# A change to a kernel

A Trainium2 kernel in raw Bass. Each change is traced through the code before it is run; then its result is given, and at the end why.

## The inputs

From the reference program:

~~~python
D_MODEL = 1024
BATCH = 1
SEQ = 256
DEPTH = 2
CHUNK = 64
N_MIXERS = 2
MIX_WIDTH = D_MODEL // 2
SGU_CHUNK = 128
SGU_HEADS = 4
SGU_HEAD_DIM = MIX_WIDTH // SGU_HEADS
CONV_WIDTH = 3
N_MEM = 256
XA_HEADS = 4
XA_HEAD_DIM = MIX_WIDTH // XA_HEADS
N_EXPERTS = 16
N_GROUPS = 4
GROUP_SIZE = N_EXPERTS // N_GROUPS
TOP_K = 2
D_EXPERT = D_MODEL // 2
N_A = (DEPTH + 1) // 2
N_B = DEPTH // 2
ALPHA = (2 * DEPTH) ** 0.25
BETA = (8 * DEPTH) ** -0.25
LN_EPS = 1e-5
H_A = 8
NOPE = 64
ROPE_D = 32
V_A = 64
Q_LORA = 256
KV_LORA = 128
W_A = H_A * V_A
H_B = 8
HD_B = 64
W_B = H_B * HD_B
H_C = 8
HD_C = 64
W_C = H_C * HD_C
DECAY_LORA = 64
AAA_LORA = 64
MV_LORA = 32
SHIFT_COLS = 3 * W_C + DECAY_LORA + AAA_LORA
ROPE_THETA = 10000.0
Q_BLOCK = 128
RWKV_DECAY_SCALE = 0.606531
GN_EPS = 64e-5
EPS = 1e-6
NEG_INF = -1e30
IN_SIZES = (Q_LORA, KV_LORA, ROPE_D, W_A,
            W_B, W_B, W_B, H_B, W_B,
            SHIFT_COLS, W_C,
            3 * D_MODEL)
IN_COLS = sum(IN_SIZES)
def setup_inputs(seed=0):
    out = dict(first_inputs(seed))
    for name, value in second_inputs(seed + 1).items():
        if name != "x":
            out[name + "_2"] = value
    return out
def setup_inputs(seed=0):
    import zlib
    import numpy as np
    out = dict(_drawn_inputs(seed))
    spreads = {}
    factors = {'sgu_ln_g': 3.352,
     'sgu_b': 2.82,
     'mla_qa_g_2': 8.0,
     'mla_kva_g_2': 8.0,
     'mla_q_g_2': 8.0,
     'mla_knope_g_2': 8.0,
     'mla_krope_g_2': 8.0,
     'fox_q_g_2': 8.0,
     'fox_k_g_2': 8.0,
     'rwkv_k_k_2': 4.502,
     'rwkv_lnx_g_2': 6.327,
     'rwkv_lnx_b_2': 6.379}
    for name, (base, spread) in spreads.items():
        noise = np.random.default_rng([zlib.crc32(name.encode()), seed]).standard_normal(out[name].shape)
        drawn = base * np.exp(spread * noise) if base else spread * noise
        out[name] = __import__('jax').numpy.asarray(drawn.astype(out[name].dtype))
    for name, factor in factors.items():
        out[name] = (out[name] * factor).astype(out[name].dtype)
    return out
~~~

## The kernel

This version passes the check below. Parts that the changes do not touch are left out, as marked.

~~~python
import concourse.bass as bass
from concourse import mybir
from contextlib import ExitStack
P = 128
T = 256
TT = T // P
D = 1024
KD = D // P
MIX = 512
KM = MIX // P
NHX = 4
XSCALE = P ** -0.5
NE, NG, GS = 16, 4, 4
F = 512
DEPTH = 2
ALPHA = (2 * DEPTH) ** 0.25
LN_EPS, RMS_EPS, GN_EPS = 1e-5, 1e-6, 64e-5
NH = 8
HC = 64
NOPE, ROPE, QK = 64, 32, 96
HALF = ROPE // 2
FOXK = 66
LAT = 416
CH = 64
DECAY = -0.606531
SLOT = 4096
RING = 4
PER_EXPERT = 3
EPB = 4
NDB = 5
LOADS_FIRST = [[SLOT] * 7, [SLOT] * 8]
LOADS_SECOND = ([KD * LAT, SLOT, 1536, 1024, SLOT, SLOT, SLOT, SLOT, SLOT, SLOT, SLOT, KD * P] + [SLOT] * 12)
C_ID, C_STRICT, C_INCL, C_BLOCK, C_TRI, C_ONES, C_ALPHA, C_LEV = [P * n for n in range(8)]
LEVELS = 6
C_CAUSAL = C_LEV + LEVELS * P
C_SCAN = C_CAUSAL + 3 * P
C_SGU = C_SCAN + 4 * P
C_COS = C_SGU + P
C_SIN = C_COS + TT * HALF
C_SEL = C_SIN + TT * HALF
C_TIE = C_SEL + 4 * NH
NCONST = C_TIE + GS * GS
CP_CONV = 0
CP_LAYER = 13 + 6 * 4
NCOLP = 12 + DEPTH * CP_LAYER
W0, A0, KK, KA, RK, V0 = range(6)
R_SGUG, R_SGUB, R_SGUBIAS, R_RB = 0, MIX, 2 * MIX, 3 * MIX
NROWA = R_RB + NE
ROWS = {}
NROWS = 0
# ... lines 51 to 54 left out
def two_blocks(nc, x0, x0T, memT0, sguT, wfirst0, wfirst1, wmoe, wsecond, wff, lora, rw, consts, colp, rowa, lnrows, rows2, out):
    f32 = mybir.dt.float32
    ALU = mybir.AluOpType
    ACT = mybir.ActivationFunctionType
    AX = mybir.AxisListType.X
    MUL, ADD, SUB, MAX, MIN = ALU.mult, ALU.add, ALU.subtract, ALU.max, ALU.min
    ctx = ExitStack()
    with ctx:
        def sb(name, n):
            return ctx.enter_context(nc.sbuf_tensor(name, [P, n], f32))[:, :]
        semaphores = {}
        def sem(name):
            if name not in semaphores:
                semaphores[name] = ctx.enter_context(nc.semaphore(name))
            return semaphores[name]
        def v3(ap, a):
            return ap.rearrange("p (a b) -> p a b", a=a)
        def v4(ap, a, b):
            return ap.rearrange("p (a b c) -> p a b c", a=a, b=b)
# ... lines 74 to 79 left out
        rows = sb("rows", NROWS)
        rwt = v3(sb("rwt", KD * NE), KD)
        small = sb("small", 640)
        ARENA = 24200
        arena = sb("arena", ARENA)
        banks = [ctx.enter_context(nc.psum_tensor(f"bank{b}", [P, 512], f32)) for b in range(8)]
        class Carve:
            def __init__(self, at=0):
                self.at = at
            def __call__(self, *shape):
                n = 1
                for s in shape:
                    n *= s
                ap = arena[:, self.at:self.at + n]
                self.at += n
                assert self.at <= ARENA, self.at
                if len(shape) == 2:
                    return v3(ap, shape[0])
                if len(shape) == 3:
                    return v4(ap, shape[0], shape[1])
                return ap
        def bc(ap, *shape):
            return ap.to_broadcast(list(shape))
        def mat(c):
            return cst[:, c:c + P]
        def mat4(c):
            return bc(mat(c).unsqueeze(1), P, 4, P)
        ident = mat(C_ID)
        def per_channel(ap, n):
            return bc(ap.unsqueeze(2), P, ap.shape[1], n)
        def per_column(ap, n):
            return bc(ap.unsqueeze(1), P, n, ap.shape[1])
        S_BN, S_MV, S_VAR, S_RSTD = small[:, 0:24], small[:, 24:28], small[:, 28:60], small[:, 60:92]
        S_MX, S_NM, S_SUM, S_RS = small[:, 92:108], small[:, 108:124], small[:, 124:140], small[:, 140:156]
        S_SC, S_SEL, S_COMB = small[:, 160:192], small[:, 192:224], small[:, 224:256]
        S_GSC, S_GRANK, S_RANK = small[:, 256:264], small[:, 264:272], small[:, 272:304]
        S_BIG, S_BIG2 = small[:, 304:432], small[:, 432:560]
        c1 = Carve()
        memT = c1(KD, T)
        qT, kT = c1(4, T), c1(4, T)
        vmem = c1(TT, MIX)
        catT = c1(KD, T)
        uT = c1(4, T)
        vv = c1(TT, MIX)
        cgT, tmpT = c1(4, T), c1(4, T)
        hpad = c1(4, T + 2)
        sgw = c1(4, P)
        rowa_sb = c1(NROWA)
        xsc, xPT = c1(NHX, TT, T), c1(NHX, TT, T)
        sg, hh = c1(TT, F), c1(TT, F)
        hT = c1(TT, KM, P)
        bgT = uT
        c2 = Carve()
        gates = c2(2, 4, T)
        sh = c2(13, T)
        rlT, klT, vlT = sh[:, 0:4, :], sh[:, 4:8, :], sh[:, 8:12, :]
# ... lines 136 to 141 left out
        base2 = c2.at
        ca = Carve(base2)
        pcol = ca(2, T + 1)
        cnat = ca(TT, LAT)
        dcol = v3(arena[:, ca.at - TT * LAT:ca.at - TT * LAT + 2 * T], 2)
        cT = ca(3, T)
        PT = v3(arena[:, ca.at - 3 * T:ca.at], 2)
        qn, kn = ca(TT, NH, QK), ca(TT, NH, QK)
        vn2 = [ca(TT, NH, HC), ca(TT, NH, HC)]
        qTt, kTt = ca(NH, T), ca(NH, T)
        Pm = ca(NH, 3 * P)
        ffn = ca(3 * TT * NH)
        sq = Pm.rearrange("p a b -> p (a b)")
        sgm = v3(qTt.rearrange("p a b -> p (a b)"), TT)
        cr = Carve(base2)
        t_at = cr.at
        lw, cum, pp, pinv, pex, aa, kk, km, t1 = (cr(4, P) for _ in range(9))
        ci = Carve(t_at)
        Tm, TTm, Xm, Nl = (ci(2, 4, P) for _ in range(4))
        rk = cr(4, P)
        tw = cr(P)
        NTm, MTm, AkT, AbT = (cr(2, 4, P) for _ in range(4))
        Vn, Kn, Rn, Bn, Kp = (cr(MIX) for _ in range(5))
        Hs = cr(2, MIX)
        states = [cr(MIX) for _ in range(3)]
        pcs, pc0 = cr(8), cr(16)
        print("arena", c1.at, ca.at, cr.at)
        def flat2(ap):
            return ap.rearrange("p a b -> p (a b)")
        v_mid = flat2(t1)[0:32, 0:T]
        nuT = v3(arena[:, t_at + 5 * 512:t_at + 7 * 512], 4)
        vdiff = v3(arena[:, t_at:t_at + 2 * 512], 4)
        Wn, mv = flat2(Xm[:, 0, :, :]), flat2(Xm[:, 1, :, :])
        uv, yv = flat2(Nl[:, 0, :, :]), flat2(Nl[:, 1, :, :])
        QT = NTm
        GT = v4(MTm.rearrange("p a b c -> p (a b c)"), 2, NH)
        ysq = flat2(Tm[:, 0, :, :])
        def rowv(name):
            a, n = ROWS[name]
            return rows[:, a:a + n]
        def colv(l, which):
            a = 12 + l * CP_LAYER + 13 + 4 * which
            return col[:, a:a + 4]
        def hc(ap, h):
            return ap[:, h * HC:(h + 1) * HC]
        class Counts:
            def __init__(self, eng, name):
                self.eng, self.step, self.n = eng, sem(name + "_step"), 0
                self.seen, self.sent = {}, {}
                self.last = None
            def take(self, name, n=1):
                self.seen[name] = self.seen.get(name, 0) + n
                self.eng.wait_ge(sem(name), self.seen[name])
            def do(self, ins):
                self.n += 1
                ins.then_inc(self.step, 1)
                self.last = (self.step, self.n)
            def signal(self, ins, name):
                self.sent[name] = self.sent.get(name, 0) + 1
                ins.then_inc(sem(name), 1)
                self.last = (sem(name), self.sent[name])
            def sync(self):
                self.eng.wait_ge(*self.last)
            def chain(self, ins):
                self.do(ins)
                self.sync()
            def full(self, b):
                self.take(f"bank_full{b}")
            def free(self, ins, b):
                self.signal(ins, f"bank_free{b}")
        class TensorCounts(Counts):
            def __init__(self, eng):
                super().__init__(eng, "pe")
                self.uses = [0] * 8
                self.slots = 0
                self.open = False
                self.pending = 0
            def bank(self, b):
                if self.uses[b]:
                    self.eng.wait_ge(sem(f"bank_free{b}"), self.uses[b])
                self.uses[b] += 1
                return banks[b]
            def read(self, *bs):
                for b in bs:
                    if self.uses[b]:
                        self.eng.wait_ge(sem(f"bank_free{b}"), self.uses[b])
            def slot(self, width=SLOT):
                self.close()
                n = self.slots
                self.slots += 1
                self.open = True
                self.eng.wait_ge(sem(f"ring_full{n % RING}"), 16 * (n // RING + 1))
                return ring[:, (n % RING) * SLOT:(n % RING) * SLOT + width]
            def close(self):
                if self.open:
                    self.pending += 1
                    self.open = False
            def mark(self, ins, full):
                if full is not None:
                    ins.then_inc(sem(f"bank_full{full}"), 1)
                elif self.pending:
                    self.pending -= 1
                    ins.then_inc(sem("ring_free"), 1)
            def mm(self, o, lhsT, rhs, start=True, stop=True, full=None, loose=False):
                self.mark(nc.tensor.matmul(o, lhsT, rhs, start=start, stop=stop, skip_group_check=loose), full)
            def tr(self, o, i, full=None):
                self.mark(nc.tensor.transpose(o, i, ident), full)
        block = ctx.enter_context(nc.Block())
        per_body = EPB * PER_EXPERT
        @block.sync
        def _(sp):
            n = 0
            def load(src, width):
                nonlocal n
                if n >= RING:
                    sp.wait_ge(sem("ring_free"), n - RING + 1)
                s = n % RING
                sp.dma_start(ring[:, s * SLOT:s * SLOT + width], src).then_inc(sem(f"ring_full{s}"), 16)
                n += 1
            sp.dma_start(x_nat, x0).then_inc(sem("x_loaded"), 16)
            for i in range(DEPTH):
                at = 0
                for width in LOADS_FIRST[i]:
                    load((wfirst0, wfirst1)[i][:, at:at + width], width)
                    at += width
                with sp.Fori(0, NE // EPB) as j:
                    for s in range(per_body):
                        sp.wait_ge(sem("ring_free"), j * per_body + (n + s - RING + 1))
                        r = (n + s) % RING
                        sp.dma_start(ring[:, r * SLOT:(r + 1) * SLOT],
                                     wmoe[i, j, s, :, :]).then_inc(sem(f"ring_full{r}"), 16)
                n += NE * PER_EXPERT
            for l in range(DEPTH):
                at = 0
# ... lines 276 to 300 left out
        def _(pe_eng):
            pe = TensorCounts(pe_eng)
            mm, tr = pe.mm, pe.tr
            def transpose_tokens(src):
                for g, b in enumerate((0, 5, 1, 6)):
                    tt, half = g // 2, g % 2
                    bank = pe.bank(b)
                    for k in range(4):
                        tr(bank[:, k * P:(k + 1) * P], src[:, tt, (4 * half + k) * P:(4 * half + k + 1) * P],
                           full=b if k == 3 else None)
                pe.read(0, 5, 1, 6)
            def proj_T(w, rhsT, bs, tiles=4):
                for m in range(tiles):
                    b = bs[m // 2]
                    if m % 2 == 0:
                        bank = pe.bank(b)
                    for k in range(KD):
                        end = k == KD - 1 and (m % 2 == 1 or m == tiles - 1)
                        mm(bank[:, (m % 2) * T:(m % 2 + 1) * T], w[:, k, m * P:(m + 1) * P], rhsT[:, k, :],
                           start=k == 0, stop=k == KD - 1, full=b if end else None)
            def proj(w, lT, bs, n=512, kt=KD, at=0):
                for tt in range(TT):
                    bank = pe.bank(bs[tt])
                    for k in range(kt):
                        mm(bank[:, 0:n], lT[:, k, tt * P:(tt + 1) * P], w[:, k, at:at + n], start=k == 0, stop=k == kt - 1,
                           full=bs[tt] if k == kt - 1 else None)
            def wslot():
                return v3(pe.slot(), KD)
            pe_eng.wait_ge(sem("cst_loaded"), 16)
            pe_eng.wait_ge(sem("memT_loaded"), 16)
            pe_eng.wait_ge(sem("xT_loaded"), 16)
            for i in range(DEPTH):
                if i:
# ... lines 334 to 337 left out
                if i == 0:
# ... lines 339 to 343 left out
                    for c in range(TT):
                        bank = pe.bank(c)
                        for h in range(4):
                            mm(bank[:, h * P:(h + 1) * P], vv[:, c, h * P:(h + 1) * P], sgw[:, h, :],
                               full=c if h == 3 else None)
                else:
# ... lines 350 to 379 left out
                transpose_tokens(x_nat)
                if i == 0:
                    pe_eng.wait_ge(sem("par_loaded"), 64)
                bank = pe.bank(5)
                for tt in range(TT):
                    for k in range(KD):
                        mm(bank[:, tt * NE:(tt + 1) * NE], xT[:, k, tt * P:(tt + 1) * P], rwt[:, k, :],
                           start=k == 0, stop=k == KD - 1, full=5 if tt and k == KD - 1 else None)
                pe.read(*range(8))
                for b in range(4):
                    mm(pe.bank(b)[:, :], mat(C_ALPHA), x_nat[:, b // 2, (b % 2) * 512:(b % 2 + 1) * 512], stop=False, loose=True)
                base = pe.slots
                with pe_eng.Fori(0, NE // EPB) as j:
                    def expert_slot(s, kt):
                        n = base + s
                        pe_eng.wait_ge(sem(f"ring_full{n % RING}"), j * (16 * per_body // RING) + 16 * (n // RING + 1))
                        return v3(ring[:, (n % RING) * SLOT:(n % RING + 1) * SLOT], kt)
                    for e in range(EPB):
                        pair = j * (EPB * TT) + (NE * TT * i + TT * e)
                        def gate(tt):
                            pe_eng.wait_ge(sem("silu_done"), pair + tt)
                            for k in range(KD):
                                ins = nc.tensor.matmul(banks[5][:, :], xT[:, k, tt * P:(tt + 1) * P], wg[:, k, :],
                                                       start=k == 0, stop=k == KD - 1)
                            ins.then_inc(sem("gate_full"), 1)
                        def up(tt):
                            pe_eng.wait_ge(sem("h_ready"), pair + tt)
                            for k in range(KD):
                                ins = nc.tensor.matmul(banks[4][:, :], xT[:, k, tt * P:(tt + 1) * P], wu[:, k, :],
                                                       start=k == 0, stop=k == KD - 1)
                            ins.then_inc(sem("up_full"), 1)
                        def turn(tt):
                            pe_eng.wait_ge(sem("h_ready"), pair + (tt + 1))
                            for k in range(KM):
                                ins = nc.tensor.transpose(banks[6 + tt][:, k * P:(k + 1) * P], hh[:, tt, k * P:(k + 1) * P], ident)
                                if k == 0 and tt == 0:
                                    ins.then_inc(sem("ring_free"), 1)
                            ins.then_inc(sem("hT_full"), 1)
                        def down(tt, n):
                            if n == 0:
                                pe_eng.wait_ge(sem("hT_ready"), pair + (tt + 1))
                            for k in range(KM):
                                ins = nc.tensor.matmul(banks[2 * tt + n][:, :], hT[:, tt, k, :], wd[:, k, n * 512:(n + 1) * 512],
                                                       start=False, stop=True, skip_group_check=True)
                                if tt == 0 and n == 0 and k == 0:
                                    ins.then_inc(sem("ring_free"), 1)
                            if tt == 1 and n == 1:
                                ins.then_inc(sem("ring_free"), 1)
                        wg = expert_slot(3 * e, KD)
                        gate(0)
                        wu = expert_slot(3 * e + 1, KD)
                        up(0)
                        gate(1)
                        turn(0)
                        up(1)
                        wd = expert_slot(3 * e + 2, KM)
                        down(0, 0)
                        turn(1)
                        down(0, 1)
                        down(1, 0)
                        down(1, 1)
                pe.slots += NE * PER_EXPERT
            def turn_qk(kdim):
                pe.take("qk_ready")
                for src, bs in ((qn, (0, 1, 5, 6)), (kn, (2, 3, 7, 5))):
                    for g in range(4):
                        tt, hg = g // 2, g % 2
                        bank = pe.bank(bs[g])
                        for h in range(4):
                            tr(bank[0:kdim, h * P:(h + 1) * P], src[:, tt, hg * 4 + h, 0:kdim], full=bs[g] if h == 3 else None)
                pe.read(0, 1, 2, 3, 5, 6, 7)
            def scores(kdim):
                for h in range(NH):
                    b = h % NDB
                    bank = pe.bank(b)
                    mm(bank[:, 0:P], qTt[0:kdim, h, 0:P], kTt[0:kdim, h, 0:P])
                    mm(bank[:, P:3 * P], qTt[0:kdim, h, P:T], kTt[0:kdim, h, :], full=b)
# ... lines 457 to 471 left out
            def merge_values():
                w = v3(pe.slot(), KM)
                pe.read(0, 1, 2, 3)
                for n in range(2):
                    proj(w, oT, (n, 2 + n), kt=KM, at=n * 512)
            def merge_gates():
                for n in range(2):
                    proj(wslot(), xT, (5, 6))
            for l in range(DEPTH):
                pe.take("h_ready2")
                transpose_tokens(y_nat)
                pe_eng.wait_ge(sem("lora_loaded"), 32 * (l + 1))
                proj(v3(pe.slot(KD * LAT), KD), xT, (0, 1), n=LAT)
                bank = pe.bank(4)
# ... lines 486 to 526 left out
                proj_T(wslot(), xT, (5, 6))
                apply(vn2[0])
                proj_T(wslot(), xT, (5, 6))
                proj_T(v3(pe.slot(KD * P), KD), xT, (7,), tiles=1)
                turn_qk(FOXK)
                scores(FOXK)
                merge_values()
                merge_gates()
                apply(vn2[1])
                proj_T(wslot(), xT, (5, 6))
                merge_values()
# ... lines 538 to 660 left out
        def _(act_eng):
            act = Counts(act_eng, "act")
            def copy_out(o, b, bank_ap, func=ACT.Copy):
                act.full(b)
                act.free(nc.scalar.activation(o, bank_ap, func), b)
            def roots(n):
                act.take("var_ready")
                act.signal(nc.scalar.activation(S_VAR[:, 0:n], S_VAR[:, 0:n], ACT.Sqrt), "std_ready")
            def turned_x():
                for g, b in ((1, 5), (3, 6)):
                    copy_out(xT[:, 4:8, (g // 2) * P:(g // 2 + 1) * P], b, v3(banks[b][:, :], 4))
            def two_tiles(dst, b, m, func=ACT.Copy):
                copy_out(dst[:, 2 * m:2 * m + 2, :], b, v3(banks[b][:, :], 2), func)
            for i in range(DEPTH):
                if i:
                    turned_x()
                two_tiles(kT, 5, 1)
                copy_out(vmem[:, 1, :], 6, banks[6][:, :])
                if i == 0:
                    two_tiles(uT, 5, 0, ACT.Gelu)
                    two_tiles(uT, 6, 1, ACT.Gelu)
                    copy_out(vv[:, 0, :], 7, banks[7][:, :], ACT.Gelu)
                    act.full(5)
                    act.free(nc.scalar.activation(vv[:, 1, :], banks[5][:, :], ACT.Gelu), 5)
                    act.sync()
                    act.signal(nc.scalar.activation(S_BIG2[:, 0:1], vv[:, 1, 0:1], ACT.Copy), "gelu_done")
                    roots(2)
                else:
                    two_tiles(bgT, 5, 0)
                    two_tiles(bgT, 6, 1)
                    two_tiles(cgT, 7, 0)
                    two_tiles(cgT, 5, 1)
                    act.sync()
                    act.signal(nc.scalar.activation(S_BIG2[:, 0:1], cgT[:, 3, 0:1], ACT.Copy), "gelu_done")
                for h in range(NHX):
                    act.take("max_ready")
                    for tt in range(TT):
                        ins = nc.scalar.activation(xsc[:, h, tt, :], xsc[:, h, tt, :], ACT.Exp, bias=S_NM[:, h * TT + tt:h * TT + tt + 1],
                                                   scale=XSCALE, accum_out=S_SUM[:, h * TT + tt:h * TT + tt + 1])
                    act.signal(ins, "exp_done")
                for h in range(NHX):
                    b = 5 + h % 3
                    copy_out(xPT[:, h, :, :], b, v3(banks[b][:, :], 2))
                roots(2)
                turned_x()
                act.full(5)
                act.free(nc.scalar.activation(S_SC, banks[5][:, 0:TT * NE], ACT.Sigmoid), 5)
                act.sync()
                act.signal(nc.scalar.activation(S_BIG2[:, 127:128], S_SC[:, 0:1], ACT.Copy), "scores_ready")
                with act_eng.Fori(0, NE // EPB) as j:
                    for e in range(EPB):
                        pair = j * (EPB * TT) + (NE * TT * i + TT * e)
                        for tt in range(TT):
                            act_eng.wait_ge(sem("gate_full"), pair + (tt + 1))
                            nc.scalar.activation(sg[:, tt, :], banks[5][:, :], ACT.Silu).then_inc(sem("silu_done"), 1)
                        for tt in range(TT):
                            act_eng.wait_ge(sem("hT_full"), pair + (tt + 1))
                            nc.scalar.activation(hT[:, tt, :, :], v3(banks[6 + tt][:, :], KM), ACT.Copy).then_inc(sem("hT_ready"), 1)
                roots(2)
            def shifted_in(n):
                for m in range(2):
                    act_shift(5 + m, 2)
            def act_shift(b, tiles):
                if act.sent.get("+shift", 0):
                    act.take("shift_done")
                act.sent["+shift"] = 1
                act.full(b)
                act.free(nc.scalar.activation(pcol[:, 0:tiles, 1:T + 1], v3(banks[b][:, 0:tiles * T], tiles), ACT.Copy), b)
                act.sync()
                act.signal(nc.scalar.activation(S_BIG2[:, 0:1], pcol[:, tiles - 1, T:T + 1], ACT.Copy), "shift_in")
            def silu_gate(g):
                for m in range(2):
                    two_tiles(gates[:, g, :, :], 5 + m, m, ACT.Silu)
            def turned_qk(kdim):
                for dst, g, b in ((qTt, 2, 5), (qTt, 3, 6), (kTt, 2, 7), (kTt, 3, 5)):
                    hg = g % 2
                    copy_out(dst[0:kdim, 4 * hg:4 * hg + 4, P:T], b, v3(banks[b][0:kdim, :], 4))
            def softmax():
                for half in range(2):
                    act.take("max_ready")
                    for h in range(4):
                        for tt in range(TT):
                            at = half * 8 + tt * 4 + h
                            span = Pm[:, half * 4 + h, 0:P] if tt == 0 else Pm[:, half * 4 + h, P:3 * P]
                            ins = nc.scalar.activation(span, span, ACT.Exp, bias=S_NM[:, at:at + 1], accum_out=S_SUM[:, at:at + 1])
                    act.signal(ins, "exp_done")
            def turned_p():
                for h in range(NH):
                    b = 5 + h % 2
                    copy_out(PT[:, h % 2, :], b, banks[b][:, 0:3 * P])
            def merge_sigmoid():
                for n in range(2):
                    for tt in range(TT):
                        copy_out(sgm[:, tt, n * 512:(n + 1) * 512], 5 + tt, banks[5 + tt][:, :], ACT.Sigmoid)
                act.sync()
                act.signal(nc.scalar.activation(S_BIG2[:, 0:1], sgm[:, 1, D - 1:D], ACT.Copy), "sgm_ready")
            for l in range(DEPTH):
                roots(2)
                turned_x()
                silu_gate(0)
                roots(6)
                act.take("gates_neg")
                lfe = ffn[:, TT * NH:2 * TT * NH]
                act.do(nc.scalar.activation(lfe, lfe, ACT.Exp))
                act.sync()
                act.signal(nc.scalar.activation(lfe, lfe, ACT.Ln, bias=1.0), "gates_ln")
                for n in range(2):
                    for tt in range(TT):
                        b = 5 + (2 * n + tt) % 3
                        act.full(b)
                        kv = v3(banks[b][:, :], 4)
                        act.do(nc.scalar.activation(kn[:, tt, 4 * n:4 * n + 4, 0:NOPE], kv[:, :, 0:NOPE], ACT.Copy))
                        act.free(nc.scalar.activation(vn2[0][:, tt, 4 * n:4 * n + 4, :], kv[:, :, NOPE:P], ACT.Copy), b)
                act.sync()
                act.signal(nc.scalar.activation(S_BIG2[:, 0:1], vn2[0][:, 1, 7, 0:1], ACT.Copy), "kv_ready")
                roots(32)
                shifted_in(0)
                shifted_in(1)
                turned_qk(QK)
                softmax()
                for tt in range(TT):
                    copy_out(vn2[1][:, tt, :, :], 5 + tt, v3(banks[5 + tt][:, :], NH))
                silu_gate(1)
                roots(32)
                turned_p()
                shifted_in(2)
                act_shift(7, 1)
                turned_qk(FOXK)
                softmax()
                merge_sigmoid()
                turned_p()
                silu_gate(0)
                merge_sigmoid()
# ... lines 794 to 820 left out
        def _(dve_eng):
            dve = Counts(dve_eng, "dve")
            v = nc.vector
            chain, do, sync = dve.chain, dve.do, dve.sync
            def copy_out(o, b, bank_ap):
                dve.full(b)
                dve.free(v.tensor_copy(o, bank_ap), b)
            def turned_x():
                for g, b in ((0, 0), (2, 1)):
                    copy_out(xT[:, 0:4, (g // 2) * P:(g // 2 + 1) * P], b, v3(banks[b][:, :], 4))
            def roots(n):
                dve.take("std_ready")
                chain(v.reciprocal(S_RSTD[:, 0:n], S_VAR[:, 0:n]))
            def mean_var(src):
                n = src.shape[2] // 512
                for tt in range(TT):
                    for s in range(n):
                        do(v.bn_stats(S_BN[:, (tt * n + s) * 6:(tt * n + s + 1) * 6], src[:, tt, s * 512:(s + 1) * 512]))
                sync()
                for tt in range(TT):
                    do(v.bn_aggr(S_MV[:, 2 * tt:2 * tt + 2], S_BN[:, tt * n * 6:(tt + 1) * n * 6]))
                sync()
                dve.signal(v.tensor_scalar(S_VAR[:, 0:TT], S_MV[:, 1:4:2], LN_EPS, None, ADD), "var_ready")
                roots(TT)
            def layer_norm(src, dst, g, b, end):
                mean_var(src)
                for tt in range(TT):
                    do(v.tensor_scalar(dst[:, tt, :], src[:, tt, :], S_MV[:, 2 * tt:2 * tt + 1], S_RSTD[:, tt:tt + 1], SUB, MUL))
                n = dst.shape[2]
                sync()
                chain(v.tensor_tensor(dst, dst, per_column(g, TT), MUL))
                dve.signal(v.tensor_tensor(dst, dst, per_column(b, TT), ADD), end)
            def two_tiles(dst, b, m):
                copy_out(dst[:, 2 * m:2 * m + 2, :], b, v3(banks[b][:, :], 2))
            dve_eng.wait_ge(sem("cst_loaded"), 16)
            dve_eng.wait_ge(sem("par_loaded"), 64)
            chain(v.tensor_tensor(sgw, sgw, mat4(C_SGU), MUL))
            dve.signal(v.tensor_copy(S_BIG[:, 0:1], sgw[:, 0, 0:1]), "sgu_w_ready")
            for i in range(DEPTH):
# ... lines 860 to 863 left out
                if i == 0:
                    for m in range(2):
                        two_tiles(qT, 2 + m, m)
                    dve.take("gelu_done")
                    layer_norm(vv, vv, rowa_sb[:, R_SGUG:R_SGUG + MIX], rowa_sb[:, R_SGUB:R_SGUB + MIX], "sgu_v_ready")
                    for c in range(TT):
                        dve.full(c)
# ... lines 871 to 874 left out
                else:
                    chain(v.memset(hpad[:, :, 0:2], 0.0))
                    dve.take("gelu_done")
                    for m in range(2):
                        dve.full(m)
                        dve.free(v.tensor_tensor(hpad[:, 2 * m:2 * m + 2, 2:], cgT[:, 2 * m:2 * m + 2, :], v3(banks[m][:, :], 2), MUL), m)
                    for m in range(2):
                        two_tiles(qT, 2 + m, m)
# ... lines 883 to 898 left out
                for h in range(NHX):
                    dve.take("exp_done")
                    chain(v.reciprocal(S_RS[:, 2 * h:2 * h + 2], S_SUM[:, 2 * h:2 * h + 2]))
                    dve.signal(v.tensor_tensor(xsc[:, h, :, :], xsc[:, h, :, :], per_channel(S_RS[:, 2 * h:2 * h + 2], T), MUL), "p_ready")
                for h in range(NHX):
                    copy_out(catT[:, 4 + h, :], 4, banks[4][:, 0:T])
                if i == 0:
                    dve_eng.wait_ge(sem("x_loaded"), 16)
                for n in range(2):
                    for tt in range(TT):
# ... lines 909 to 912 left out
                sync()
                dve_eng.wait_ge(sem("rows_loaded"), 16 * (2 * i + 1))
                layer_norm(y_nat, x_nat, rows[:, 0:D], rows[:, D:2 * D], "x_ready")
                turned_x()
                dve.take("scores_ready")
                sel4 = v3(S_SEL, TT * NG)
                chain(v.tensor_tensor(v3(S_SEL, TT), v3(S_SC, TT), per_column(rowa_sb[:, R_RB:R_RB + NE], TT), ADD))
                pairs = v3(S_BIG[:, 0:48], TT * NG)
                do(v.tensor_tensor(pairs[:, :, 0:3], sel4[:, :, 1:4], bc(sel4[:, :, 0:1], P, TT * NG, 3), ADD))
# ... lines 922 to 924 left out
                def ranks(vals, a, dst):
                    other = bc(vals.unsqueeze(2), P, a, GS, GS)
                    own = bc(vals.unsqueeze(3), P, a, GS, GS)
                    n = a * GS * GS
                    gt, eq = S_BIG[:, 0:n], S_BIG2[:, 0:n]
                    do(v.tensor_tensor(v4(gt, a, GS), other, own, ALU.is_gt))
                    chain(v.tensor_tensor(v4(eq, a, GS), other, own, ALU.is_equal))
                    chain(v.tensor_tensor(v3(eq, a), v3(eq, a), per_column(cst[:, C_TIE:C_TIE + GS * GS], a), MUL))
                    chain(v.tensor_tensor(gt, gt, eq, ADD))
                    chain(v.tensor_reduce(dst, v3(gt, a * GS), AX, ADD))
                ranks(v3(S_GSC, TT), TT, S_GRANK)
                ranks(sel4, TT * NG, S_RANK)
                do(v.tensor_scalar(S_GRANK, S_GRANK, 0.5, None, ALU.is_lt))
                chain(v.tensor_scalar(S_RANK, S_RANK, 1.5, None, ALU.is_lt))
                chain(v.tensor_tensor(v3(S_RANK, TT * NG), v3(S_RANK, TT * NG), per_channel(S_GRANK, GS), MUL))
                chain(v.tensor_tensor(S_COMB, S_SC, S_RANK, MUL))
                chain(v.tensor_reduce(S_RS[:, 0:TT], v3(S_COMB, TT), AX, ADD))
                chain(v.reciprocal(S_RS[:, 0:TT], S_RS[:, 0:TT]))
                chain(v.tensor_tensor(v3(S_COMB, TT), v3(S_COMB, TT), per_channel(S_RS[:, 0:TT], NE), MUL))
                with dve_eng.Fori(0, NE // EPB) as j:
                    for e in range(EPB):
                        for tt in range(TT):
                            pair = j * (EPB * TT) + (NE * TT * i + TT * e + tt + 1)
                            dve_eng.wait_ge(sem("up_full"), pair)
                            dve_eng.wait_ge(sem("silu_done"), pair)
                            v.scalar_tensor_tensor(hh[:, tt, :], banks[4][:, :], S_COMB[:, bass.ds(j * EPB + (tt * NE + e), 1)], sg[:, tt, :],
                                                   MUL, MUL).then_inc(sem("h_ready"), 1)
                dve_eng.wait_ge(sem("ring_free"), sum(len(LOADS_FIRST[k]) for k in range(i + 1)) + NE * PER_EXPERT * (i + 1))
                for b in range(4):
                    dve.free(v.tensor_copy(y_nat[:, b // 2, (b % 2) * 512:(b % 2 + 1) * 512], banks[b][:, :]), b)
                sync()
                dve_eng.wait_ge(sem("rows_loaded"), 16 * (2 * i + 2))
                layer_norm(y_nat, x_nat, rows[:, 0:D], rows[:, D:2 * D], "x_ready")
            sync()
            def squares(src, a, n, dst):
                s = v3(sq[:, 0:a * n], a)
                chain(v.tensor_tensor(s, src, src, MUL))
                do(v.tensor_reduce(dst, s, AX, ADD))
            def mean_eps(at, n, width, eps, last):
                ins = v.tensor_scalar(S_VAR[:, at:at + n], S_VAR[:, at:at + n], 1.0 / width, eps, MUL, ADD)
                dve.signal(ins, "var_ready") if last else do(ins)
            def scaled(view, r, gain, a, n):
                chain(v.tensor_tensor(view, view, per_channel(r, n), MUL))
                chain(v.tensor_tensor(view, view, per_column(gain, a), MUL))
            def rope(src, dst, nh):
# ... lines 970 to 982 left out
            def flat3(ap):
                return ap.rearrange("p a b c -> p (a b) c")
            def shift(l, first, tiles):
                dve.take("shift_in")
                chain(v.tensor_tensor(dcol[:, 0:tiles, :], pcol[:, 0:tiles, 0:T], pcol[:, 0:tiles, 1:T + 1], SUB))
                for m in range(tiles):
                    mu = 12 + l * CP_LAYER + first + m
                    ins = v.scalar_tensor_tensor(sh[:, first + m, :], dcol[:, m, :], col[:, mu:mu + 1], pcol[:, m, 1:T + 1], MUL, ADD)
                    if m == tiles - 1:
                        dve.signal(ins, "shift_done")
                    else:
                        do(ins)
            def turned_qk(kdim):
                for dst, g, b in ((qTt, 0, 0), (qTt, 1, 1), (kTt, 0, 2), (kTt, 1, 3)):
                    copy_out(dst[0:kdim, 4 * g:4 * g + 4, 0:P], b, v3(banks[b][0:kdim, :], 4))
            def softmax(scale):
                for half in range(2):
                    for h in range(4 * half, 4 * half + 4):
                        b = h % NDB
                        dve.full(b)
                        dve.free(v.scalar_tensor_tensor(Pm[:, h, :], banks[b][:, 0:3 * P], scale, cst[:, C_CAUSAL:C_CAUSAL + 3 * P], MUL, ADD), b)
                    sync()
                    hs, at = slice(4 * half, 4 * half + 4), 8 * half
                    do(v.tensor_reduce(S_MX[:, at:at + 4], Pm[:, hs, 0:P], AX, MAX))
                    chain(v.tensor_reduce(S_MX[:, at + 4:at + 8], Pm[:, hs, P:3 * P], AX, MAX))
                    dve.signal(v.tensor_scalar(S_NM[:, at:at + 8], S_MX[:, at:at + 8], -1.0, None, MUL), "max_ready")
            def normalise():
                for half in range(2):
                    hs, at = slice(4 * half, 4 * half + 4), 8 * half
                    dve.take("exp_done")
                    chain(v.reciprocal(S_RS[:, at:at + 8], S_SUM[:, at:at + 8]))
                    do(v.tensor_tensor(Pm[:, hs, 0:P], Pm[:, hs, 0:P], per_channel(S_RS[:, at:at + 4], P), MUL))
                    dve.signal(v.tensor_tensor(Pm[:, hs, P:3 * P], Pm[:, hs, P:3 * P], per_channel(S_RS[:, at + 4:at + 8], T), MUL), "p_ready")
            def gated_out(g):
                for j in range(4):
                    dve.full(j)
                    dve.free(v.tensor_tensor(oT[:, j, :], banks[j][:, 0:T], gates[:, g, j, :], MUL), j)
            def merge(first):
                dve.take("sgm_ready")
                for n in range(2):
                    for tt in range(TT):
                        b = n + 2 * tt
                        dve.full(b)
                        half = slice(n * 512, (n + 1) * 512)
                        o = merged[:, tt, half] if first else sgm[:, tt, half]
                        dve.free(v.tensor_tensor(o, banks[b][:, :], sgm[:, tt, half], MUL), b)
                sync()
                if not first:
                    do(v.tensor_tensor(merged, merged, sgm, ADD))
            for l in range(DEPTH):
                for tt in range(TT):
# ... lines 1034 to 1037 left out
                roots(TT)
                dve_eng.wait_ge(sem("rows_loaded"), 16 * (2 * DEPTH + l + 1))
                for tt in range(TT):
                    ins = v.scalar_tensor_tensor(y_nat[:, tt, :], x_nat[:, tt, :], S_RSTD[:, tt:tt + 1], rowv("norm"), MUL, MUL)
# ... lines 1042 to 1054 left out
                scaled(cnat[:, :, 0:256], S_RSTD[:, 0:2], rowv("qa"), TT, 256)
                chain(v.tensor_tensor(cnat[:, :, 256:384], cnat[:, :, 256:384], per_channel(S_RSTD[:, 2:4], 128), MUL))
                dve.signal(v.tensor_tensor(cnat[:, :, 256:384], cnat[:, :, 256:384], per_column(rowv("kva"), TT), MUL), "lat_ready")
                n = TT * NH
# ... lines 1059 to 1074 left out
                sync()
                dve.take("kv_ready")
                qf, kf = flat3(qn), flat3(kn)
                squares(qf, TT * NH, QK, S_VAR[:, 0:16])
# ... lines 1079 to 1088 left out
                dve.signal(krope, "qk_ready")
                chain(v.memset(pcol[:, :, 0:1], 0.0))
                for t in range(0, 8, 2):
                    shift(l, t, 2)
# ... lines 1093 to 1101 left out
                sync()
                sqf = flat2(sgm)
                for src, at in ((qf, 0), (kf, 16)):
                    s = v3(sqf[:, 0:TT * NH * HC], TT * NH)
# ... lines 1106 to 1132 left out
                else:
                    copy_out(v_mid, 4, banks[4][0:32, 0:T])
                    for g in range(2):
                        dve.full(g)
                        dve.free(v.tensor_tensor(nuT[:, 2 * g:2 * g + 2, :], v3(banks[g][:, :], 2), per_channel(colv(l, V0)[:, 2 * g:2 * g + 2], T), ADD), g)
                    sync()
                    dve.signal(v.tensor_tensor(vdiff, vfirst, vlT, SUB), "nu_in")
# ... lines 1140 to 1143 left out
                for tt in range(TT):
                    tok = slice(tt * P, (tt + 1) * P)
                    r_, k_, v_ = rlT[:, :, tok], klT[:, :, tok], vlT[:, :, tok]
                    dve.signal(v.tensor_copy(S_BIG[:, 0:1], sh[:, 12, 0:1]), "shift_all")
                    chain(v.tensor_tensor(kk, k_, per_channel(colv(l, KK), P), MUL))
                    dve.signal(v.tensor_tensor(t1, kk, kk, MUL), "ksq_ready")
                    dve.full(0)
                    dve.free(v.tensor_tensor(lw, v3(banks[0][:, :], 4), per_channel(colv(l, W0), P), ADD), 0)
                    dve.full(1)
                    dve.free(v.tensor_tensor(aa, v3(banks[1][:, :], 4), per_channel(colv(l, A0), P), ADD), 1)
                    sync()
                    dve.signal(v.tensor_copy(S_BIG[:, 0:1], sh[:, 12, 0:1]), "wa_in")
# ... lines 1156 to 1166 left out
                    chain(v.tensor_scalar(flat2(t1), flat2(aa), -1.0, None, ADD))
                    chain(v.tensor_tensor(t1, t1, per_channel(colv(l, KA), P), MUL))
                    chain(v.tensor_scalar(flat2(t1), flat2(t1), 1.0, None, ADD))
                    chain(v.tensor_tensor(km, t1, k_, MUL))
                    chain(v.tensor_tensor(rk, km, r_, MUL))
                    chain(v.tensor_tensor(rk, rk, per_channel(colv(l, RK), P), MUL))
                    do(v.tensor_scalar(flat2(aa), flat2(aa), -1.0, None, MUL))
                    dve.take("decay_ready")
# ... lines 1175 to 1179 left out
                    def to_end(dst, src):
                        return v.tensor_tensor(dst.rearrange("p a (c t) -> p (a c) t", c=2), src.rearrange("p a (c t) -> p (a c) t", c=2),
                                               per_channel(pcs, CH), MUL)
                    do(to_end(cum, aa))
                    do(to_end(lw, pinv))
# ... lines 1185 to 1190 left out
                    dve.full(4)
                    do(v.tensor_copy(S_RS[:, 0:NH], banks[4][:, 0:NH]))
                    dve.free(v.tensor_copy(pc0[0:64, :], banks[4][0:64, 64:80]), 4)
                    copy_out(Kp, 3, banks[3][:, :])
# ... lines 1195 to 1237 left out
                    chain(v.tensor_scalar(S_MX[:, 0:NH], S_MX[:, 0:NH], 1.0 / HC, None, MUL))
                    chain(v.tensor_tensor(y3, y3, per_channel(S_MX[:, 0:NH], HC), SUB))
                    chain(v.tensor_tensor(ysq, yv, yv, MUL))
                    chain(v.tensor_reduce(S_VAR[:, 0:NH], q3, AX, ADD))
                    mean_eps(0, NH, HC, GN_EPS, True)
                    roots(NH)
                    chain(v.tensor_tensor(y3, y3, per_channel(S_RSTD[:, 0:NH], HC), MUL))
                    chain(v.tensor_tensor(yv, yv, rowv("lg"), MUL))
                    do(v.tensor_tensor(q3, v3(Vn, NH), per_channel(S_RS[:, 0:NH], HC), MUL))
                    chain(v.tensor_tensor(yv, yv, rowv("lb"), ADD))
                    dve.signal(v.tensor_tensor(yv, yv, ysq, ADD), "y_ready")
# ... lines 1249 to 1284 left out
    for at, f in ((C_COS, np.cos), (C_SIN, np.sin)):
# ... lines 1286 to 1292 left out
def kernel(**inputs):
# ... lines 1294 to 1297 left out
    a = {k: np.asarray(v) for k, v in inputs.items()}
    def tiles(w):
        k, n = w.shape
        return w.reshape(k // P, P, n).transpose(1, 0, 2).reshape(P, -1)
    def cut(w, edges):
        return [tiles(w[:, lo:hi]) for lo, hi in zip(edges[:-1], edges[1:])]
    def chan(w):
        return w.reshape(-1, P).T
    def cat(parts):
        return np.ascontiguousarray(np.concatenate(parts, axis=1))
    halves, half3, half4 = (0, 512, 1024), (0, 512, 1024, 1536), (0, 512, 1024, 1536, 2048)
    first = [cat(cut(a["w_kv"][i], halves) + cut(w, e) + cut(a["w_out"][i], halves))
             for i, (w, e) in enumerate(((a["w_in_a"][0], half3), (a["w_in_b"][0], half4)))]
    moe = np.empty((DEPTH, NE, PER_EXPERT, P, SLOT), np.float32)
    for s, name, k in ((0, "w_gate", KD), (1, "w_up", KD), (2, "w_down", KM)):
        w = a[name]
        moe[:, :, s] = w.reshape(DEPTH, NE, k, P, w.shape[-1]).transpose(0, 1, 3, 2, 4).reshape(DEPTH, NE, P, SLOT)
    moe = moe.reshape(DEPTH, NE // EPB, EPB * PER_EXPERT, P, SLOT)
    at = np.cumsum([0, LAT, MIX, MIX, MIX, MIX, NH, MIX, MIX, MIX, MIX, 128, MIX])
# ... lines 1317 to 1321 left out
        def c(lo, n=MIX):
            return tiles(w[:, lo:lo + n])
# ... lines 1324 to 1351 left out
    aps = [nc.dram_tensor(k, v.shape, mybir.dt.float32, kind="ExternalInput").ap() for k, v in arrays.items()]
    out = nc.dram_tensor("out", (P, TT, D), mybir.dt.float32, kind="ExternalOutput").ap()
# ... lines 1354 to 1358 left out
~~~

## The check

Each version is built for the chip and then run in the instruction-level simulator with its race detector on. The run must end, and the outputs must be finite and agree with the reference within bounds. A version can fail by a data race, a semaphore race, a deadlock, NaN or inf, wrong values, a read of memory that it has not written, or a refusal by the build. The simulator fills memory that was never written with NaN and refuses most reads of bytes that still belong to an earlier tile. The race detector takes semaphore waits and drains, with what follows from them, as order. Queue order serves between TensorE's matmuls and transposes, except in the row-tile case below; on another engine it does not order a compute instruction's write after an earlier compute instruction's read, whatever the distance. It also counts as data races, when nothing orders them, two engines on one PSUM bank and 32-partition quadrant, reads included; two matmuls from different row tiles of one tiling mode into one bank and quadrant; and two Pool instructions in which different Q7 cores both read or both write the same 16 partitions, the cores being counted from each operand's start partition. A wait on an engine's compute instruction covers its earlier compute instructions. Most reads of SBUF or PSUM bytes last written under another tensor's name are refused, padding included.

## Change 1, to the kernel above

~~~diff
--- before.py
+++ after.py
@@ -26,6 +26,7 @@
 SLOT = 4096
 RING = 4
 PER_EXPERT = 3
+PAIRS = NE * TT + 1
 EPB = 4
 NDB = 5
 LOADS_FIRST = [[SLOT] * 7, [SLOT] * 8]
@@ -114,6 +115,7 @@
         S_SC, S_SEL, S_COMB = small[:, 160:192], small[:, 192:224], small[:, 224:256]
         S_GSC, S_GRANK, S_RANK = small[:, 256:264], small[:, 264:272], small[:, 272:304]
         S_BIG, S_BIG2 = small[:, 304:432], small[:, 432:560]
+        S_MARK = small[:, 600:604]
         c1 = Carve()
         memT = c1(KD, T)
         qT, kT = c1(4, T), c1(4, T)
@@ -165,7 +167,6 @@
         Hs = cr(2, MIX)
         states = [cr(MIX) for _ in range(3)]
         pcs, pc0 = cr(8), cr(16)
-        print("arena", c1.at, ca.at, cr.at)
         def flat2(ap):
             return ap.rearrange("p a b -> p (a b)")
         v_mid = flat2(t1)[0:32, 0:T]
@@ -395,7 +396,7 @@
                         pe_eng.wait_ge(sem(f"ring_full{n % RING}"), j * (16 * per_body // RING) + 16 * (n // RING + 1))
                         return v3(ring[:, (n % RING) * SLOT:(n % RING + 1) * SLOT], kt)
                     for e in range(EPB):
-                        pair = j * (EPB * TT) + (NE * TT * i + TT * e)
+                        pair = j * (EPB * TT) + (PAIRS * i + 1 + TT * e)
                         def gate(tt):
                             pe_eng.wait_ge(sem("silu_done"), pair + tt)
                             for k in range(KD):
@@ -417,7 +418,7 @@
                             ins.then_inc(sem("hT_full"), 1)
                         def down(tt, n):
                             if n == 0:
-                                pe_eng.wait_ge(sem("hT_ready"), pair + (tt + 1))
+                                pe_eng.wait_ge(sem("hT_ready"), pair + (tt - i))
                             for k in range(KM):
                                 ins = nc.tensor.matmul(banks[2 * tt + n][:, :], hT[:, tt, k, :], wd[:, k, n * 512:(n + 1) * 512],
                                                        start=False, stop=True, skip_group_check=True)
@@ -683,7 +684,7 @@
                     act.full(5)
                     act.free(nc.scalar.activation(vv[:, 1, :], banks[5][:, :], ACT.Gelu), 5)
                     act.sync()
-                    act.signal(nc.scalar.activation(S_BIG2[:, 0:1], vv[:, 1, 0:1], ACT.Copy), "gelu_done")
+                    act.signal(nc.scalar.activation(S_MARK[:, 0:1], vv[:, 1, 0:1], ACT.Copy), "gelu_done")
                     roots(2)
                 else:
                     two_tiles(bgT, 5, 0)
@@ -691,7 +692,7 @@
                     two_tiles(cgT, 7, 0)
                     two_tiles(cgT, 5, 1)
                     act.sync()
-                    act.signal(nc.scalar.activation(S_BIG2[:, 0:1], cgT[:, 3, 0:1], ACT.Copy), "gelu_done")
+                    act.signal(nc.scalar.activation(S_MARK[:, 0:1], cgT[:, 3, 0:1], ACT.Copy), "gelu_done")
                 for h in range(NHX):
                     act.take("max_ready")
                     for tt in range(TT):
@@ -706,7 +707,8 @@
                 act.full(5)
                 act.free(nc.scalar.activation(S_SC, banks[5][:, 0:TT * NE], ACT.Sigmoid), 5)
                 act.sync()
-                act.signal(nc.scalar.activation(S_BIG2[:, 127:128], S_SC[:, 0:1], ACT.Copy), "scores_ready")
+                act.signal(nc.scalar.activation(S_MARK[:, 1:2], S_SC[:, 0:1], ACT.Copy), "scores_ready")
+                nc.scalar.activation(S_MARK[:, 2:3], S_SC[:, 0:1], ACT.Silu).then_inc(sem("silu_done"), 1)
                 with act_eng.Fori(0, NE // EPB) as j:
                     for e in range(EPB):
                         pair = j * (EPB * TT) + (NE * TT * i + TT * e)
@@ -727,7 +729,7 @@
                 act.full(b)
                 act.free(nc.scalar.activation(pcol[:, 0:tiles, 1:T + 1], v3(banks[b][:, 0:tiles * T], tiles), ACT.Copy), b)
                 act.sync()
-                act.signal(nc.scalar.activation(S_BIG2[:, 0:1], pcol[:, tiles - 1, T:T + 1], ACT.Copy), "shift_in")
+                act.signal(nc.scalar.activation(S_MARK[:, 0:1], pcol[:, tiles - 1, T:T + 1], ACT.Copy), "shift_in")
             def silu_gate(g):
                 for m in range(2):
                     two_tiles(gates[:, g, :, :], 5 + m, m, ACT.Silu)
@@ -753,7 +755,7 @@
                     for tt in range(TT):
                         copy_out(sgm[:, tt, n * 512:(n + 1) * 512], 5 + tt, banks[5 + tt][:, :], ACT.Sigmoid)
                 act.sync()
-                act.signal(nc.scalar.activation(S_BIG2[:, 0:1], sgm[:, 1, D - 1:D], ACT.Copy), "sgm_ready")
+                act.signal(nc.scalar.activation(S_MARK[:, 0:1], sgm[:, 1, D - 1:D], ACT.Copy), "sgm_ready")
             for l in range(DEPTH):
                 roots(2)
                 turned_x()
@@ -772,7 +774,7 @@
                         act.do(nc.scalar.activation(kn[:, tt, 4 * n:4 * n + 4, 0:NOPE], kv[:, :, 0:NOPE], ACT.Copy))
                         act.free(nc.scalar.activation(vn2[0][:, tt, 4 * n:4 * n + 4, :], kv[:, :, NOPE:P], ACT.Copy), b)
                 act.sync()
-                act.signal(nc.scalar.activation(S_BIG2[:, 0:1], vn2[0][:, 1, 7, 0:1], ACT.Copy), "kv_ready")
+                act.signal(nc.scalar.activation(S_MARK[:, 0:1], vn2[0][:, 1, 7, 0:1], ACT.Copy), "kv_ready")
                 roots(32)
                 shifted_in(0)
                 shifted_in(1)
@@ -940,13 +942,14 @@
                 chain(v.tensor_tensor(S_COMB, S_SC, S_RANK, MUL))
                 chain(v.tensor_reduce(S_RS[:, 0:TT], v3(S_COMB, TT), AX, ADD))
                 chain(v.reciprocal(S_RS[:, 0:TT], S_RS[:, 0:TT]))
-                chain(v.tensor_tensor(v3(S_COMB, TT), v3(S_COMB, TT), per_channel(S_RS[:, 0:TT], NE), MUL))
+                v.tensor_tensor(v3(S_COMB, TT), v3(S_COMB, TT), per_channel(S_RS[:, 0:TT], NE), MUL).then_inc(sem("h_ready"), 1)
+                dve_eng.wait_ge(sem("h_ready"), PAIRS * i + 1)
                 with dve_eng.Fori(0, NE // EPB) as j:
                     for e in range(EPB):
                         for tt in range(TT):
                             pair = j * (EPB * TT) + (NE * TT * i + TT * e + tt + 1)
                             dve_eng.wait_ge(sem("up_full"), pair)
-                            dve_eng.wait_ge(sem("silu_done"), pair)
+                            dve_eng.wait_ge(sem("silu_done"), pair + (i + 1))
                             v.scalar_tensor_tensor(hh[:, tt, :], banks[4][:, :], S_COMB[:, bass.ds(j * EPB + (tt * NE + e), 1)], sg[:, tt, :],
                                                    MUL, MUL).then_inc(sem("h_ready"), 1)
                 dve_eng.wait_ge(sem("ring_free"), sum(len(LOADS_FIRST[k]) for k in range(i + 1)) + NE * PER_EXPERT * (i + 1))
~~~

### Trace

1. The hunks in order.
- Constants: adds `PAIRS = NE * TT + 1`, which is 33.
- `S_MARK = small[:, 600:604]`, inside `small`, which is 640 wide.
- The `print` is removed.
- PE: `pair` becomes `j*8 + (33*i + 1 + 2*e)`. It feeds the waits on `silu_done`, `h_ready` and `hT_ready`.
- PE `down`: the `hT_ready` wait becomes `pair + (tt - i)`.
- ACT: six marker copies move from `S_BIG2` to `S_MARK` column 0 (`gelu_done` twice, `shift_in`, `sgm_ready`, `kv_ready`) or column 1 (`scores_ready`).
- ACT: a new Silu into `S_MARK[:, 2:3]` increments `silu_done`.
- DVE: the last `S_COMB` multiply increments `h_ready` instead of `dve_step`, and a wait on `h_ready` at `PAIRS * i + 1` follows.
- DVE: the loop's `silu_done` wait adds `i + 1`.

2. `silu_done` producers. ACT gives one marker plus 4 × 4 × 2 = 32 loop increments per layer, so 33. Layer 0 has the marker at 1 and the loop at 2 to 33. Layer 1 has the marker at 34 and the loop at 35 to 66. Only ACT increments it in the printed code.
PE `gate(tt)` waits `pair + tt`. At i=0, j=0, e=0 that is 1 for tt=0 (the marker) and 2 for tt=1 (the first Silu, so bank 5 has been read). At i=0, j=1, e=2 it is 8+1+4 = 13 for tt=0. Pairs 0 to 11 of the loop have then finished, and value 13 is exactly the twelfth loop Silu plus the marker. At the last trip, i=1, j=3, e=3, tt=1, it is 24+34+6+1 = 65, one Silu before the end. Bank 5 is never overwritten while a Silu reads it.

3. DVE's wait on the same semaphore is `pair + (i + 1)`, with `pair = 8j + 32i + 2e + tt + 1`. First: 1+1 = 2, the first real Silu. Layer 1 first: 33+2 = 35, correct. Last: 64+2 = 66, the final one. `sg[:, tt, :]` is therefore complete when read.

4. `h_ready` producers. DVE gives one from the `S_COMB` multiply and 32 from the loop, again 33 per layer.
- `up(tt)` waits `pair + tt`: 1 then 2 at the first trip, meaning routing is done, then h of tile 0 has read bank 4. In the next expert `up(0)` waits 3, so both tiles' reads of bank 4 are over.
- `turn(tt)` waits `pair + (tt + 1)`: 2 and 3, exactly the writes of `hh[:, 0]` and `hh[:, 1]`. At the last trip tt=1 it is 24+34+6+2 = 66, the total.
- The name `h_ready2` is a different semaphore.

5. `hT_ready` gets no marker, so it still has 32 per layer. The wait is `8j + 33i + 1 + 2e + tt - i`, which is `8j + 32i + 2e + tt + 1`. First: 1. Layer 1 first: 34 + (0-1) = 33, the first ACT copy of layer 1. Last: 24+34+6+(1-1) = 64. The added -1 leaves a positive constant of at least 33, so the wait value is never below a real count.

6. `gate_full`, `up_full` and `hT_full` keep 32 increments per layer. ACT's `pair` and DVE's `pair` for `up_full` keep the 32i base. Was a consumer moved to the new base by mistake? PE only increments these three, and the two consumers are untouched. Consistent.

7. Is there a cycle at the loop's entry? `gate(0)` needs the ACT marker. That follows the Sigmoid, which needs router scores in bank 5 from PE, issued before the loop. `up(0)` needs DVE routing, which needs `scores_ready`, signalled just before the marker. Neither ACT's marker nor DVE's routing waits on anything from the expert loop. Then gate, silu, up, h and turn follow one another as before. No wait points backward.

8. The replaced `chain`. It had incremented `dve_step` and waited. The multiply now increments `h_ready`, and `dve_eng.wait_ge(sem("h_ready"), PAIRS * i + 1)` waits 1 in layer 0 and 34 in layer 1. In layer 0 the increments stop at 33 before the layer 1 multiply, so 34 can only be met by that multiply. The read of `S_COMB` in the loop is ordered after its write, as the Trainium skill's VectorE page demands, since its DRAIN does not make a same-engine read safe.
`dve.n` is not advanced for the multiply, and neither is its semaphore, so later `sync()` values agree. `dve.last` still names the reciprocal until `dve.free` resets it before the next `sync()`.

9. Layer 1 rewrites `S_COMB` while layer 0's loop read it on the same queue. Between them lies `sync()` after the four `dve.free` copies; that wait covers the earlier loop instructions. Closed.

10. The Silu marker's operands. It reads `S_SC[:, 0:1]`; the Sigmoid into `S_SC` is followed by `act.sync()`, so the read is ordered. DVE only reads `S_SC` in the printed lines, and two reads of these SBUF columns do not conflict. Layer 1's Sigmoid overwrites `S_SC` after this read: the `gelu_done` branch has `act.sync()` on a later ACT instruction, which covers the marker. ACT on SBUF fp32 with [P, 1] operands is legal.

11. `S_MARK` writes. Columns 600 to 603 lie past `S_BIG2`, which ends at 560, and no printed line names them otherwise. Only ACT writes them, and nothing reads them. Column 0 is rewritten many times; each printed rewrite follows an `act.sync()` whose awaited instruction is later than the preceding marker. Column 1 also follows one. Column 2 is written once per layer, with layer 1's `gelu_done` sync between. The write-after-write order is covered by waits, not by queue order alone.

12. Moving the markers out of `S_BIG2`. Did any reader depend on the old bytes? The markers' values were used by no printed line; the consumers take the semaphores. `ranks` writes `eq` with n = 8·16 = 128 columns, which included the old column 127; that overlap is now gone. Omitted lines may also use `S_BIG2`, but the move only removes writes from it.

13. Cross-iteration buffers. `sg[:, 0]` is rewritten after `gate_full` of the next expert. PE issued that gate after `turn(1)` had waited for both h values, so DVE's reads are done. `hh` is rewritten after `up_full`, from matmuls that follow the transposes on PE, where completion is in program order by the skill's TensorE page. Bank 6 is rewritten by `turn(0)` only after `down` waited for the ACT copy. All three survive the renumbering.

14. Forecast. Every shifted count meets its producer exactly in both layers, and no fault was found. The riskiest access is the dynamic read of `S_COMB` by the first loop instruction, closed by the wait at `PAIRS * i + 1`. Next is the `hT_ready` wait at `tt - i`, which returns to the 32-per-layer base. The version should pass.

Verdict before the run: it passes the check (chance of passing: 94 in 100).

### Result

The version passed the check.

## Why change 1 passed

A near version failed with a data race:

~~~text
RaceCondition: Single-core race (core 0)
WRITE(small) without proper synchronization with prior op WRITE(small) which is Activation instruction #26, but this WRITE is only synchronized with Activation instructions through #25.
Prior Instruction I-5168 : ACT Activation out=[dt.float32@small_set+558:[[640, 128], [1, 1]]] in=[dt.float32@small_set+160:[[640, 128], [1, 1]], 0, 1, 0] func=ActivationFunctionType.Silu  update:S[silu_done]++1
[cut]
~~~

From that version to this one (the hunks that bear on the fault; 6 others are left out):

~~~diff
--- before.py
+++ after.py
@@ -116,4 +116,5 @@
         S_GSC, S_GRANK, S_RANK = small[:, 256:264], small[:, 264:272], small[:, 272:304]
         S_BIG, S_BIG2 = small[:, 304:432], small[:, 432:560]
+        S_MARK = small[:, 600:604]
         c1 = Carve()
         memT = c1(KD, T)
@@ -708,6 +708,6 @@
                 act.free(nc.scalar.activation(S_SC, banks[5][:, 0:TT * NE], ACT.Sigmoid), 5)
                 act.sync()
-                act.signal(nc.scalar.activation(S_BIG2[:, 127:128], S_SC[:, 0:1], ACT.Copy), "scores_ready")
-                nc.scalar.activation(S_BIG2[:, 126:127], S_SC[:, 0:1], ACT.Silu).then_inc(sem("silu_done"), 1)
+                act.signal(nc.scalar.activation(S_MARK[:, 1:2], S_SC[:, 0:1], ACT.Copy), "scores_ready")
+                nc.scalar.activation(S_MARK[:, 2:3], S_SC[:, 0:1], ACT.Silu).then_inc(sem("silu_done"), 1)
                 with act_eng.Fori(0, NE // EPB) as j:
                     for e in range(EPB):
~~~

The easiest place to break is the destination of the added Silu. It is issued just after the `"scores_ready"` copy and increments only `silu_done`. DVE enters routing after `dve.take("scores_ready")`, which covers the copy and earlier ACT work but not the later Silu.

In the near version the Silu wrote `S_BIG2[:, 126:127]`, element 432 + 126 = 558 of `small`, as the message prints. `ranks(sel4, TT * NG, S_RANK)` has n = 8·4·4 = 128, so its `eq` covers elements 432 to 559. The first `ranks` call, n = 32, does not reach 558. The cut message does not name the later write; it is likely the `ALU.is_equal` one.

Counting layer 0's ACT instructions puts the copy at #25 and the Silu at #26, matching "only synchronized with Activation instructions through #25". The message supplies the deciding rule: the later write needs a wait that covers the earlier one.

Now `S_MARK[:, 2:3]` is element 602, past `S_BIG2`, and no printed DVE line writes it. The old copy at column 127 was safe because its own increment is what DVE awaits. The shifted counts also meet their producers.

On a chip. No chip run of this version is shown, and a pass in the simulator leaves that open.

The trace in hindsight. The forecast was right. 

Step 11 decided it: the marker columns lie past 560 and only ACT writes them in the printed lines. Step 12 counted n = 128 and saw the overlap with old column 127, but did not say that a Silu marker there, unlike the copy, would come after the instruction DVE awaits. Step 14 named the `S_COMB` read as riskiest, while the near run broke at the marker's destination.

Recounted, the last waits are 65 and 66 on `silu_done`, 66 on `h_ready` and 64 on `hT_ready`, as the trace has them. The pass settles for the simulator the renumbering and the doubt about left-out lines in steps 10 to 12, which spoke of printed lines only.

To carry over. When an instruction is added after the one whose semaphore another engine awaits, check that its scratch destination is outside everything that engine writes before a wait that covers the added instruction, using the largest extent of each scratch view.
